# A change to a kernel

A Trainium2 kernel in raw Bass. Each change is traced through the code before it is run; then its result is given, and at the end why.

## The inputs

From the reference program:

~~~python
D_MODEL = 1024
BATCH = 1
SEQ = 1024
DEPTH = 2
CHUNK = 64
N_META = 16
N_A_LAYERS = DEPTH // 2
N_B_LAYERS = DEPTH - N_A_LAYERS
GDN_HEADS = 8
GDN_HEAD_DIM = 128
GDN_WIDTH = GDN_HEADS * GDN_HEAD_DIM
CONV_WIDTH = 4
SB_HEADS = 16
SB_HEAD_DIM = 64
SB_WIDTH = SB_HEADS * SB_HEAD_DIM
SB_BLOCK = 128
D_FF = -(-(8 * D_MODEL) // (3 * 256)) * 256
GDN_IN_COLS = 4 * GDN_WIDTH + 2 * GDN_HEADS
EPS = 1e-6
kernel_name = "yoco_gdn_stickbreaking_hybrid"
_drawn_inputs = setup_inputs
def setup_inputs(seed: int = 0) -> dict:
    key = jax.random.key(seed)
    ks = jax.random.split(key, 20)
    f32 = jnp.float32
    dense = lambda k, shape, fan_in: jax.random.normal(k, shape, f32) * (fan_in ** -0.5)
    gain = lambda k, shape: 1.0 + 0.02 * jax.random.normal(k, shape, f32)
    dt = jnp.exp(jax.random.uniform(ks[5], (N_A_LAYERS, GDN_HEADS), f32, math.log(1e-3), math.log(1e-1)))
    return {
        "x": jax.random.normal(ks[0], (BATCH, SEQ, D_MODEL), f32),
        "meta_tokens": jax.random.normal(ks[1], (N_META, D_MODEL), f32),
        "gdn_norm_g": gain(ks[2], (N_A_LAYERS, D_MODEL)),
        "gdn_w_in": dense(ks[3], (N_A_LAYERS, D_MODEL, GDN_IN_COLS), D_MODEL),
        "gdn_conv_w": dense(ks[4], (N_A_LAYERS, CONV_WIDTH, 3 * GDN_WIDTH), CONV_WIDTH),
        "gdn_a_log": jnp.log(jax.random.uniform(ks[6], (N_A_LAYERS, GDN_HEADS), f32, 1.0, 16.0)),
        "gdn_dt_bias": dt + jnp.log(-jnp.expm1(-dt)),
        "gdn_onorm_g": gain(ks[7], (N_A_LAYERS, GDN_HEAD_DIM)),
        "gdn_w_out": dense(ks[8], (N_A_LAYERS, GDN_WIDTH, D_MODEL), GDN_WIDTH),
        "kv_norm_g": gain(ks[9], (D_MODEL,)),
        "w_kv": dense(ks[10], (D_MODEL, 2 * SB_WIDTH), D_MODEL),
        "sb_norm_g": gain(ks[11], (N_B_LAYERS, D_MODEL)),
        "sb_w_q": dense(ks[12], (N_B_LAYERS, D_MODEL, SB_WIDTH), D_MODEL),
        "sb_w_o": dense(ks[13], (N_B_LAYERS, SB_WIDTH, D_MODEL), SB_WIDTH),
        "ffn_norm_g": gain(ks[14], (DEPTH, D_MODEL)),
        "ffn_w_gate_up": dense(ks[15], (DEPTH, D_MODEL, 2 * D_FF), D_MODEL),
        "ffn_w_down": dense(ks[16], (DEPTH, D_FF, D_MODEL), D_FF),
        "final_norm_g": gain(ks[17], (D_MODEL,)),
    }
def setup_inputs(seed=0):
    import zlib
    import numpy as np
    out = dict(_drawn_inputs(seed))
    spreads = {}
    factors = {'gdn_onorm_g': 4.438,
     'kv_norm_g': 5.395,
     'sb_norm_g': 8.0,
     'ffn_norm_g': 3.021,
     'final_norm_g': 2.872}
    for name, (base, spread) in spreads.items():
        noise = np.random.default_rng([zlib.crc32(name.encode()), seed]).standard_normal(out[name].shape)
        drawn = base * np.exp(spread * noise) if base else spread * noise
        out[name] = __import__('jax').numpy.asarray(drawn.astype(out[name].dtype))
    for name, factor in factors.items():
        out[name] = (out[name] * factor).astype(out[name].dtype)
    return out
~~~

## The kernel

This version passes the check below. Parts that the changes do not touch are left out, as marked.

~~~python
import concourse.bass as bass
from concourse import mybir
from contextlib import ExitStack
F32 = mybir.dt.float32
F32R = mybir.dt.float32r
BF16 = mybir.dt.bfloat16
ALU = mybir.AluOpType
ACT = mybir.ActivationFunctionType
D = 1024
KT = D // 128
SEQ = 1024
META = 16
L = SEQ + META
# ... lines 14 to 17 left out
NC = L // C
# ... lines 19 to 23 left out
QB = SEQ // 128
PAIRS = 8
ALL_CH = [(0, 348), (348, 346), (694, 346)]
SEQ_CH = [(META, 512), (META + 512, 512)]
SEQ_NCH = [(META + 256 * i, 256) for i in range(4)]
# ... lines 29 to 49 left out
    rest = C - full * 2 * b
    return ([(0, full, 2 * b)] if full else []) + ([(full * 2 * b, 1, rest)] if rest else [])
CONSTS = 5 + sum(3 if w > 1 << v else 1 for v in range(LEVELS) for _, _, w in level_blocks(1 << v))
def pair_groups():
    gs = [("V", 0, 0, 4, "act"), ("V", 0, 4, 4, "act"), ("V", 0, 8, 1, "act")]
    for u in range(2 * QB):
        i = u % QB
        gs.append(("W", u, 0, min(4, i + 1), "act"))
# ... lines 58 to 64 stand in the diff
def copied(n, engine):
    return sum(g[4] == engine for g in GROUPS[:n])
Z0 = (3 * 512, 0)
def group_numbers(kind, u=0):
    return [n for n, g in enumerate(GROUPS) if g[0] == kind and g[1] == u]
def down_banks(nch):
    return list(range(2 * nch, 8)) + list(range(nch, 2 * nch))
def trunk(nc, x, meta_tokens, gdn_norm_g, gdn_w_in, gdn_conv_w, gdn_a_log, gdn_dt_bias, gdn_onorm_g,
          gdn_w_out, kv_norm_g, w_kv, sb_norm_g, sb_w_q, sb_w_o, ffn_norm_g, ffn_w_gate_up,
          ffn_w_down, final_norm_g, out):
    ds = bass.ds
    s_in = nc.dram_tensor("s_in", (NC, 128, 32 * C), F32).ap()
    s_kv = nc.dram_tensor("s_kv", (16, 128, L), F32).ap()
    s_q = nc.dram_tensor("s_q", (8, 128, SEQ), F32).ap()
# ... lines 79 to 87 left out
    with ctx:
        def sem(name):
            return ctx.enter_context(nc.semaphore(name))
        def keep(name, shape, dt=F32):
            return ctx.enter_context(nc.sbuf_tensor(name, shape, dt))
        hT = keep("hT", [128, KT, L])
        XH = keep("XH", [128, KT, L], F32R)
        XL = keep("XL", [128, KT, L], F32R)
# ... lines 96 to 110 left out
        with ExitStack() as a:
# ... lines 112 to 120 left out
            with ExitStack() as b:
                cin = b.enter_context(nc.sbuf_tensor("cin", [128, L + 3], F32))
                cac = b.enter_context(nc.sbuf_tensor("cac", [128, L], F32))
                obuf = b.enter_context(nc.sbuf_tensor("obuf", [128, 2, L], F32))
            with ExitStack() as b:
                gact = b.enter_context(nc.sbuf_tensor("gact", [128, L], F32))
                aact = b.enter_context(nc.sbuf_tensor("aact", [128, L], F32))
                AH = b.enter_context(nc.sbuf_tensor("AH", [128, 2, L], F32R))
                AL = b.enter_context(nc.sbuf_tensor("AL", [128, 2, L], F32R))
# ... lines 130 to 133 left out
        with ExitStack() as a:
# ... lines 135 to 142 left out
            B = [{n: core(f"{n}{g}", s) for n, s in [
# ... lines 144 to 146 left out
                ("X", [C, GW]), ("V", [C, 512]), ("K", [C, 512]), ("Kd", [C, 512]),
                ("Ke", [C, 512]), ("u", [C, 512]), ("S", [128, 512]),
                ("o", [128, GW]), ("kdx", [C, HG])]} for g in range(2)]
            for b in B:
                b["tg"], b["WT"], b["on"] = b["X"], b["dec"], b["Qd"]
        with ExitStack() as a:
            def att(name, shape, dt=F32):
                return a.enter_context(nc.sbuf_tensor(name, shape, dt))
            kraw = [att(f"kraw{i}", [128, L]) for i in range(2)]
            qraw = [att(f"qraw{i}", [128, SEQ]) for i in range(2)]
            KH = [att(f"KH{i}", [128, L], F32R) for i in range(2)]
            KL = [att(f"KL{i}", [128, L], F32R) for i in range(2)]
            QS = [att(f"QS{i}", [128, SEQ], F32R) for i in range(2)]
            vT = att("vT", [128, L])
            Vt = att("Vt", [128, 9, 128])
            kp = [att(f"kp{i}", [128, L]) for i in range(2)]
            sg = [att(f"sg{i}", [128, L]) for i in range(2)]
            Pr = [att(f"Pr{i}", [128, L + 1]) for i in range(2)]
# ... lines 165 to 171 stand in the diff
        raw_in = [sem(f"raw_in{s}") for s in range(6)]
        w_hi = sem("w_hi")
        w_lo = sem("w_lo")
        mm_chunk = sem("mm_chunk")
        taken = sem("taken")
        d_mm = sem("d_mm")
        d_add = sem("d_add")
        sq_r, ss_r, r_r, xn_r, xh_r, xl_r = (sem(n) for n in (
            "sq_r", "ss_r", "r_r", "xn_r", "xh_r", "xl_r"))
        ssln, cin0, c_dt = sem("ssln"), sem("cin0"), sem("c_dt")
        x_in, p_in, cst, cst2, x_tr, x_cpa, x_cpv, p_tr, p_cp = (sem(n) for n in (
            "x_in", "p_in", "cst", "cst2", "x_tr", "x_cpa", "x_cpv", "p_tr", "p_cp"))
        ab_in, ab_h, ab_l, ab_mm, ab_cp, sml = (sem(n) for n in (
            "ab_in", "ab_h", "ab_l", "ab_mm", "ab_cp", "sml"))
        conv = sem("conv")
        ob = sem("ob")
        stored = [sem("stored0"), sem("stored1")]
        silu_g, act_a, act_h, act_l = (sem(n) for n in ("silu_g", "act_a", "act_h", "act_l"))
        o_tr, o_cpa, o_cpv, o_out = sem("o_tr"), sem("o_cpa"), sem("o_cpv"), [sem("o_out0"), sem("o_out1")]
# ... lines 191 to 194 left out
            NORMS[name] = (chs, n0, col)
            n0 += len(chs)
        XL0 = {n: NORMS[n][1] for n in NORMS}
        def xn_needed(norm, ph, ch):
            return XL0[norm] + (ch + 1) * (len(NORMS[norm][0]) // ph.nch)
        cs = {}
        for n in ("sq tg ss gb rn eg kn dm qd dmm dec kk tr att nt0 kt kde nt lt u1 t1p t1 x xc tu u "
                  "wt wtc up us op sp sm2 snew oc osq oss orn on1 on2 oh ol").split():
# ... lines 203 to 210 stand in the diff
            w = {P_GO: w_go, P_KV: w_kvv, P_Q: w_q, P_O: w_o}[ph]
            return w[:, :, ds(j * 128, 128)]
        def slot3(t):
            return t[:, :].rearrange("p (k n) -> p k n", k=KT)
        def ffn_jobs(layer, g, last=False):
            gu, dn = w_gu[layer], w_dn[layer]
            col = g * 256
            return [gu[:, :, ds(FF + col, 128)], gu[:, :, ds(col + 128, 128)],
                    gu[:, :, ds(FF + col + 128, 128)],
                    None if last else gu[:, :, ds(col + 256, 128)], (dn, g * 2), (dn, g * 2 + 1)]
        @block.sync
        def _(sp):
# ... lines 223 to 228 left out
            sp.dma_start(xin[0:META, 8, :], meta_tokens).then_inc(x_in, 16)
# ... lines 230 to 236 left out
            with sp.Fori(0, GH - 1) as h:
                for s in range(4):
                    sp.wait_ge(w_lo, h * 4 + s + 1)
                    sp.dma_start(slot3(raw[s]), w_in[:, :, ds(h * 128 + s * D + 128, 128)]).then_inc(raw_in[s], 16)
# ... lines 241 to 245 left out
            with sp.Fori(0, NC) as c:
                for g in range(2):
                    sp.wait_ge(cs["kn"][g], c)
                    sp.wait_ge(cs["sq"][g], c)
                    sp.wait_ge(cs["tr"][g], c)
                sp.dma_start(Xc[:, :, :], s_in[ds(c, 1), :, 0:24 * C].rearrange("a p (t j) -> p (a t) j", j=C)).then_inc(c_load, 16)
                for g in range(2):
                    sp.wait_ge(cs["on2"][g], c)
                sp.dma_start(Gt[:, :, :], s_in[ds(c, 1), :, 24 * C:32 * C].rearrange("a p (t j) -> p (a t) j", j=C)).then_inc(c_gate, 16)
            for g in range(2):
                sp.wait_ge(cs["ol"][g], NC)
# ... lines 257 to 264 left out
            def ffn(ph, layer):
                sp.wait_ge(w_lo, ph.job0)
                sp.dma_start(slot3(raw[0]), w_gu[layer][:, :, 0:128]).then_inc(raw_in[0], 16)
                def group(g, first, last):
                    for i, src in enumerate(ffn_jobs(layer, g, last)):
                        if src is None:
                            continue
                        s = (1 + i - (last and i > 3)) % 6
                        if not (first and s):
                            sp.wait_ge(w_lo, g * 6 + (ph.job0 + 1 + i - (last and i > 3) - 5))
                        dst = raw[s]
                        if isinstance(src, tuple):
                            sp.dma_start(dst[:, :], src[0][ds(src[1], 1)].rearrange("a p n -> p (a n)")).then_inc(raw_in[s], 16)
                        else:
                            sp.dma_start(slot3(dst), src).then_inc(raw_in[s], 16)
                group(0, True, False)
                with sp.Fori(1, FG - 1) as g:
                    group(g, False, False)
                group(FG - 1, False, True)
# ... lines 284 to 290 left out
            def load_head(j, b):
                for half in range(2):
                    rows = slice(64 * half, 64 * half + 64)
                    sp.dma_start(kraw[b][rows, :], s_kv[ds(j, 1), 64 * b:64 * b + 64].rearrange("a p n -> p (a n)")).then_inc(t_load[b], 16)
                    sp.dma_start(qraw[b][rows, :], s_q[ds(j, 1), 64 * b:64 * b + 64].rearrange("a p n -> p (a n)")).then_inc(t_load[b], 16)
            def load_v(j):
                sp.dma_start(vT[:, :], s_kv[ds(j + 8, 1)].rearrange("a p n -> p (a n)")).then_inc(t_vload, 16)
            load_head(0, 0)
            load_v(0)
            load_head(0, 1)
            with sp.Fori(0, PAIRS - 1) as i:
                sp.wait_ge(t_lo, i * 4 + 2)
                load_head(i + 1, 0)
                sp.wait_ge(t_tr, i * NGR + 3)
# ... lines 305 to 311 stand in the diff
                sp.wait_ge(o_cpa, t + 1)
                sp.wait_ge(o_cpv, t + 1)
                sp.dma_start(out[0, t * 128:(t + 1) * 128, :], fo[:, t % 2, :]).then_inc(o_out[t % 2], 16)
            for b in range(2):
                sp.wait_ge(o_out[b], 16 * QB // 2)
            for b in range(2):
                sp.wait_ge(stored[b], 16 * 28)
        @block.gpsimd
        def _(pool):
# ... lines 321 to 359 left out
            with pool.Fori(0, GH) as h:
# ... lines 361 to 370 left out
            with pool.Fori(0, NC) as c:
# ... lines 372 to 377 left out
                pool.tensor_copy(cur[:, :], sm[:, ds(c, 1), :].rearrange("p a n -> p (a n)")).then_inc(c_cur, 1)
                pool.wait_ge(c_load, c * 16 + 16)
                pool.wait_ge(c_cur, c + 1)
                for g in range(2):
# ... lines 382 to 385 left out
                    pool.tensor_tensor(b["sq"][:, :, :].rearrange("p w (h j) -> p w h j", h=HG), src, src,
                                       ALU.mult).then_inc(cs["sq"][g], 1)
                    pool.wait_ge(cs["gb"][g], c)
                    pool.tensor_tensor(b["tg"][:, :].rearrange("p (h j) -> p h j", h=HG),
                                       tri[:, :].unsqueeze(1).broadcast_to([C, HG, C]),
                                       cur[:, 32 + HG * g:32 + HG * g + HG].unsqueeze(2).broadcast_to([C, HG, C]),
                                       ALU.mult).then_inc(cs["tg"][g], 1)
# ... lines 393 to 398 left out
                for g in range(2):
# ... lines 400 to 402 left out
                    pool.tensor_tensor(nt3, nt3, cur[:, 8 + HG * g:8 + HG * g + HG].unsqueeze(2).broadcast_to([C, HG, C]),
                                       ALU.mult).then_inc(cs["nt"][g], 1)
                for v in range(LEVELS):
                    for g in range(2):
# ... lines 407 to 415 left out
                        pool.tensor_tensor(b["LT"][:, v % LTB, :].rearrange("p (h j) -> p h j", h=HG),
                                           b["NT"][:, :].rearrange("p (h j) -> p h j", h=HG),
                                           lvl[:, v, :].unsqueeze(1).broadcast_to([C, HG, C]),
                                           ALU.mult).then_inc(cs["lt"][g], 1)
                        if v == 2:
# ... lines 421 to 423 left out
                            pool.tensor_tensor(b["Kd"][:, :].rearrange("p (h d) -> p h d", h=HG), k3,
                                               b["kdx"][:, :].unsqueeze(2).broadcast_to([C, HG, 128]),
                                               ALU.mult).then_inc(cs["kde"][g], 1)
                            pool.tensor_tensor(b["Ke"][:, :].rearrange("p (h d) -> p h d", h=HG), k3,
                                               cur[:, 24 + HG * g:24 + HG * g + HG].unsqueeze(2).broadcast_to([C, HG, 128]),
                                               ALU.mult).then_inc(cs["kde"][g], 1)
                for g in range(2):
# ... lines 431 to 434 left out
                    pool.tensor_tensor(s3, s3, egl.broadcast_to([128, HG, 128]), ALU.mult).then_inc(cs["sm2"][g], 1)
                for g in range(2):
                    b = B[g]
                    pool.wait_ge(cs["oc"][g], c + 1)
                    pool.tensor_tensor(b["sq"][:, 0, :], b["o"][:, :], b["o"][:, :], ALU.mult).then_inc(cs["osq"][g], 1)
            for g in range(2):
                pool.wait_ge(cs["ol"][g], NC)
            with pool.Fori(0, 4) as i:
                for s in range(4):
                    pool.wait_ge(taken, i * 12 + (TAKEN0[P_KV] + 3 * (s + 1)))
                    pool.dma_start(s_kv[ds(i * 4 + s, 1)].rearrange("a p n -> p (a n)"), obuf[:, s % 2, :]).then_inc(stored[s % 2], 16)
            with pool.Fori(0, 2) as i:
                for s in range(4):
                    pool.wait_ge(taken, i * 8 + (TAKEN0[P_Q] + 2 * (s + 1)))
                    pool.dma_start(s_q[ds(i * 4 + s, 1)].rearrange("a p n -> p (a n)"), obuf[:, s % 2, 0:SEQ]).then_inc(stored[s % 2], 16)
            for b in range(2):
                pool.wait_ge(stored[b], 16 * 28)
# ... lines 452 to 479 stand in the diff
                act.wait_ge(raw_in[s], count)
                act.activation(WH[s][:, :], raw[s][:, :], ACT.Copy).then_inc(w_hi, 1)
            def norm(name, h_ready):
                chs, n0, _ = NORMS[name]
                for j, (t0, n) in enumerate(chs):
                    h_ready(act, j)
                    act.wait_ge(ss_r, n0 + j)
# ... lines 487 to 491 left out
                    act.activation(r, PS[:, j, 0:n], ACT.Ln, bias=epsc[:, 0:1], scale=1.0 / D).then_inc(ssln, 1)
                    act.wait_ge(ssln, n0 + j + 1)
                    act.activation(r, r, ACT.Exp, scale=-0.5).then_inc(r_r, 1)
                    act.wait_ge(xn_r, n0 + j + 1)
                    if name != "fin":
                        act.activation(XH[:, :, t0:t0 + n], xnb[:, :, 0:n], ACT.Copy).then_inc(xh_r, 1)
            for t in range(9):
                n = META if t == 8 else 128
                t0 = 0 if t == 8 else META + 128 * t
                act.wait_ge(x_tr, 2 * t + 1)
                act.activation(hT[:, 0:4, t0:t0 + n],
                               PS[:, 2 * (t % 3), :].rearrange("p (k n) -> p k n", k=4)[:, :, 0:n], ACT.Copy).then_inc(x_cpa, 1)
# ... lines 504 to 506 left out
            act.activation(wabH[:, :, :], wab[:, :, :], ACT.Copy).then_inc(ab_h, 1)
            for s in range(4):
                hi(s, 16)
            act.wait_ge(xl_r, 3)
            def in_job(h, s, last):
                b = s % 2
                for ch, (t0, n) in enumerate(ALL_CH):
                    act.wait_ge(mm_chunk, h * 12 + (3 * s + ch + 1))
                    src = PS[:, 3 * b + ch, 0:n]
                    if s < 3:
                        act.activation(cin[:, 3 + t0:3 + t0 + n], src, ACT.Copy).then_inc(taken, 1)
# ... lines 518 to 521 left out
                if not last:
                    hi(s, h * 16 + 32)
# ... lines 524 to 527 left out
            with act.Fori(0, GH - 1) as h:
# ... lines 529 to 534 left out
            act.activation(t80[1][:, :, :], t80[1][:, :, :], ACT.Exp, scale=-1.0).then_inc(sml, 1)
            act.activation(t80[2][:, :, :], ab[:, :, 8:16], ACT.Exp, scale=-1.0).then_inc(sml, 1)
# ... lines 537 to 540 left out
            act.activation(sm[:, :, 0:8], PS[0:C, 7, 0:8 * NC].rearrange("p (c h) -> p c h", h=8), ACT.Copy).then_inc(sml, 1)
            act.wait_ge(sml, 14)
            act.activation(t80[3][:, :, :], sm[:, :, 0:8], ACT.Exp).then_inc(sml, 1)
            with act.Fori(0, NC) as c:
                for g in range(2):
# ... lines 546 to 550 left out
                    act.activation(b["rr"][:, :, :], b["rr"][:, :, :], ACT.Exp, scale=-0.5).then_inc(cs["rn"][g], 1)
# ... lines 552 to 559 left out
                for g in range(2):
                    b = B[g]
                    act.wait_ge(cs["tr"][g], c + 1)
                    act.activation(b["K"][:, :], PS[0:C, 4 * g + 2, :], ACT.Copy)
                    act.activation(b["V"][:, :], PS[0:C, 4 * g + 3, :], ACT.Copy).then_inc(cs["kt"][g], 1)
                for v in range(LEVELS - 1):
                    for g in range(2):
                        b = B[g]
                        act.wait_ge(cs["x"][g], c * (LEVELS - 1) + v + 1)
                        act.activation(b["X"][:, :], PS[0:C, 4 * g + 1, 0:GW], ACT.Copy).then_inc(cs["xc"][g], 1)
                for g in range(2):
                    b = B[g]
                    act.wait_ge(cs["wt"][g], c + 1)
                    act.activation(b["WT"][:, :], PS[:, 4 * g, 0:GW], ACT.Copy).then_inc(cs["wtc"][g], 1)
                for g in range(2):
                    b = B[g]
                    act.wait_ge(cs["op"][g], c + 1)
                    act.activation(b["o"][:, :], PS[:, 4 * g + 2, 0:GW], ACT.Copy).then_inc(cs["oc"][g], 1)
                for g in range(2):
                    b = B[g]
                    act.wait_ge(cs["oss"][g], c + 1)
                    act.activation(b["rr"][:, 0, :], PS[:, 4 * g, 0:GW], ACT.Ln, bias=epsc[:, 0:1], scale=1.0 / GD).then_inc(cs["orn"][g], 1)
                    act.wait_ge(cs["orn"][g], c * 2 + 1)
                    act.activation(b["rr"][:, 0, :], b["rr"][:, 0, :], ACT.Exp, scale=-0.5).then_inc(cs["orn"][g], 1)
                for g in range(2):
                    b = B[g]
                    act.wait_ge(cs["on2"][g], c + 1)
                    act.activation(XH[:, HG * g:HG * g + HG, ds(c * C, C)],
                                   b["on"][:, :].rearrange("p (h j) -> p h j", h=HG), ACT.Copy).then_inc(cs["oh"][g], 1)
            for g in range(2):
                act.wait_ge(cs["ol"][g], NC)
# ... lines 591 to 598 left out
            def ffn(ph, layer, name, h_ready):
                nch, chs = ph.nch, ph.chunks
                t00 = chs[0][0]
                W = chs[-1][0] + chs[-1][1] - t00
# ... lines 603 to 605 left out
                def activate(g, t):
# ... lines 607 to 613 left out
                    act.activation(AH[:, t, 0:W], aact[:, 0:W], ACT.Copy).then_inc(act_h, 1)
                def body(g, nxt):
                    activate(g, 0)
                    activate(g, 1)
                    if nxt:
                        for s in (1, 2, 3, 4):
                            act.wait_ge(mm_chunk, g * (4 * nch) + (ph.mm0 + nch * (s + 1)))
                            hi(s, g * 16 + 16 * (ph.slot0[s] + 2))
                        act.wait_ge(d_mm, g * DU + (d0 + DU))
                        hi(5, g * 16 + 16 * (ph.slot0[5] + 2))
                    if nxt == 1:
                        hi(0, g * 16 + 16 * (ph.slot0[0] + 3))
                act.wait_ge(mm_chunk, ph.mm0)
                hi(0, 16 * (ph.slot0[0] + 1))
                norm(name, h_ready)
                for s in range(1, 6):
                    hi(s, 16 * (ph.slot0[s] + 1))
                act.wait_ge(mm_chunk, ph.mm0 + nch)
                hi(0, 16 * (ph.slot0[0] + 2))
                act.wait_ge(xl_r, XL0[name] + len(NORMS[name][0]))
                with act.Fori(0, FG - 2) as g:
# ... lines 635 to 641 left out
            def project(ph, name, tiles0):
                act.wait_ge(xl_r, XL0[name] + len(NORMS[name][0]))
                for l in range(ph.jobs):
                    b = l % 2
                    act.wait_ge(stored[b], 16 * ((tiles0 + l) // 2))
                    for ch, (t0, n) in enumerate(ph.chunks):
                        o0 = t0 - ph.chunks[0][0]
                        act.wait_ge(mm_chunk, ph.mm0 + ph.nch * l + ch + 1)
                        act.activation(obuf[:, b, o0:o0 + n], PS[:, ph.nch * b + ch, 0:n], ACT.Copy).then_inc(taken, 1)
                    next_split(ph, l)
            first_splits(P_KV)
            act.wait_ge(d_mm, 24 * FG)
            norm("kv", lambda e, j: e.wait_ge(d_add, 24 * (FG - 1) + 8 * (j + 1)))
            project(P_KV, "kv", 32)
            first_splits(P_Q)
            for b in range(2):
                act.wait_ge(stored[b], 16 * 24)
# ... lines 659 to 681 stand in the diff
                dst = Vt if kind == "V" else wT[u % 2]
                act.activation(dst[0:rows, k0:k0 + nb, :], src[0:rows], ACT.Copy).then_inc(t_ca, 1)
            def split_head(j, b):
                act.wait_ge(t_load[b], j * 64 + 64)
                act.activation(KH[b][:, :], kraw[b][:, :], ACT.Copy).then_inc(t_hi, 1)
                act.activation(QS[b][:, :], qraw[b][:, :], ACT.Copy).then_inc(t_hi, 1)
            def pair(j, last):
# ... lines 689 to 699 stand in the diff
                        split_head(j + 1, 0)
                if not last:
                    split_head(j + 1, 1)
                head_out(j, 1)
                for n in group_numbers("O"):
                    copy_group(j, n)
            def head_out(j, b):
                free(act, t_pv, j * 16 + (8 * b + 8))
                act.activation(ot[:, :, 64 * b:64 * b + 64], PS[:, 7, :].rearrange("p (i d) -> p i d", d=64), ACT.Copy).then_inc(t_o, 1)
# ... lines 709 to 719 stand in the diff
            ffn(P_F1, 1, "f1", lambda e, j: e.wait_ge(taken, TAKEN0[P_O] + P_O.mm))
            act.wait_ge(d_mm, 24 * FG + 16 * FG)
            norm("fin", lambda e, j: e.wait_ge(d_add, 24 * FG + 16 * (FG - 1) + 8 * (j // 2 + 1)))
            for t in range(QB):
                act.wait_ge(o_tr, 2 * t + 1)
                if t >= 2:
                    act.wait_ge(o_out[t % 2], 16 * (t // 2))
                act.activation(fo[:, t % 2, 0:512], PS[:, 4 + 2 * (t % 2), :], ACT.Copy).then_inc(o_cpa, 1)
        @block.vector
        def _(dve):
            own = {"n": 0}
            def norm(name):
                chs, n0, col = NORMS[name]
                for j, (t0, n) in enumerate(chs):
# ... lines 734 to 737 left out
                    if name == "fin":
                        for m in range(KT):
                            dst = hT[:, m, t0:t0 + n]
                            x_ = dve.scalar_tensor_tensor(dst, hT[:, m, t0:t0 + n], pvec[:, col + m:col + m + 1],
                                                          rs[:, (n0 + j) % 2, 0:n], ALU.mult, ALU.mult)
                        x_.then_inc(xn_r, 1)
                        continue
                    for m in range(KT):
                        x_ = dve.scalar_tensor_tensor(xnb[:, m, 0:n], hT[:, m, t0:t0 + n], pvec[:, col + m:col + m + 1],
                                                      rs[:, (n0 + j) % 2, 0:n], ALU.mult, ALU.mult)
# ... lines 748 to 750 left out
                    dve.tensor_tensor(XL[:, :, t0:t0 + n], xnb[:, :, 0:n], XH[:, :, t0:t0 + n].bitcast(F32),
                                      ALU.subtract).then_inc(xl_r, 1)
            def lo(s, count):
                dve.wait_ge(w_hi, count)
                dve.tensor_tensor(WL[s][:, :], raw[s][:, :], WH[s][:, :].bitcast(F32), ALU.subtract).then_inc(w_lo, 1)
            for t in range(9):
                n = META if t == 8 else 128
                t0 = 0 if t == 8 else META + 128 * t
# ... lines 759 to 767 left out
            dve.tensor_tensor(wabL[:, :, :], wab[:, :, :], wabH[:, :, :].bitcast(F32), ALU.subtract).then_inc(ab_l, 1)
# ... lines 769 to 800 left out
            dve.scalar_tensor_tensor(t80[1][:, :, :], t80[0][:, :, :], -1.0, t80[0][:, :, :], ALU.mult, ALU.max).then_inc(sml, 1)
# ... lines 802 to 807 left out
            dve.scalar_tensor_tensor(sm[:, :, 32:40], t80[0][:, :, :], -1.0, alog[:, :].unsqueeze(1).broadcast_to([C, NC, 8]),
                                     ALU.mult, ALU.mult).then_inc(sml, 1)
            dve.reciprocal(sm[:, :, 16:24], t80[2][:, :, :]).then_inc(sml, 1)
            dve.wait_ge(sml, 11)
            dve.tensor_scalar(sm[:, :, 8:16], sm[:, :, 16:24], -1.0, None, ALU.mult).then_inc(sml, 1)
            dve.wait_ge(sml, 15)
            dve.tensor_scalar(sm[:, :, 24:32], t80[3][:, :, :], -1.0, None, ALU.mult).then_inc(sml, 1)
            with dve.Fori(0, NC) as c:
                dve.wait_ge(c_cur, c + 1)
                dve.wait_ge(c_load, c * 16 + 16)
                for g in range(2):
# ... lines 819 to 827 left out
                    dve.tensor_tensor(b["kdx"][:, :].unsqueeze(2), gb[:, :, C - 1:C], gj, ALU.subtract).then_inc(cs["dm"][g], 1)
                    dve.wait_ge(cs["rn"][g], c * 2 + 2)
                    dve.tensor_tensor(b["KQ"][:, 0, :], k3, b["rr"][:, 1, :], ALU.mult)
                    dve.scalar_tensor_tensor(b["KQ"][:, 1, :], q3, GD ** -0.5, b["rr"][:, 0, :], ALU.mult, ALU.mult).then_inc(cs["kn"][g], 1)
                    dve.wait_ge(cs["kn"][g], c + 1)
                    dve.wait_ge(cs["eg"][g], c + 1)
                    dve.tensor_tensor(b["Qd"][:, :], b["KQ"][:, 1, :], b["EG"][:, :], ALU.mult).then_inc(cs["qd"][g], 1)
                for g in range(2):
# ... lines 836 to 839 left out
                    dve.tensor_tensor(b["NT"][:, :], PS[0:C, 4 * g, 0:GW], b["dec"][0:C, :], ALU.mult).then_inc(cs["nt0"][g], 1)
                    dve.tensor_tensor(b["attn"][:, :], PS[0:C, 4 * g + 1, 0:GW], b["dec"][0:C, :], ALU.mult).then_inc(cs["att"][g], 1)
# ... lines 842 to 860 left out
                for g in range(2):
                    b = B[g]
                    dve.wait_ge(cs["up"][g], c + 1)
                    dve.tensor_tensor(b["u"][:, :].rearrange("p (h d) -> p h d", h=HG),
                                      PS[0:C, 4 * g + 1, :].rearrange("p (h d) -> p h d", h=HG),
                                      cur[:, 16 + HG * g:16 + HG * g + HG].unsqueeze(2).broadcast_to([C, HG, 128]),
                                      ALU.mult).then_inc(cs["us"][g], 1)
# ... lines 868 to 871 left out
                    dve.tensor_tensor(b["S"][:, :], PS[:, 4 * g + 3, :], b["S"][:, :], ALU.add).then_inc(cs["snew"][g], 1)
                dve.wait_ge(c_gate, c * 16 + 16)
                for g in range(2):
# ... lines 875 to 877 left out
                    dve.tensor_tensor(b["on"][:, :], b["o"][:, :], b["rr"][:, 0, :], ALU.mult).then_inc(cs["on1"][g], 1)
                    dve.wait_ge(cs["on1"][g], c + 1)
                    dve.scalar_tensor_tensor(b["on"][:, :], b["on"][:, :], pvec[:, ON:ON + 1],
                                             Gt[:, HG * g:HG * g + HG, :].rearrange("p h j -> p (h j)"),
                                             ALU.mult, ALU.mult).then_inc(cs["on2"][g], 1)
                for g in range(2):
                    b = B[g]
                    dve.wait_ge(cs["on2"][g], c + 1)
                    dve.wait_ge(cs["oh"][g], c + 1)
                    dst = slice(HG * g, HG * g + HG)
                    dve.tensor_tensor(XL[:, dst, ds(c * C, C)], v3(b["on"][:, :]),
                                      XH[:, dst, ds(c * C, C)].bitcast(F32), ALU.subtract).then_inc(cs["ol"][g], 1)
# ... lines 890 to 899 left out
            def ffn(ph, layer):
                nch, chs = ph.nch, ph.chunks
                t00 = chs[0][0]
                W = chs[-1][0] + chs[-1][1] - t00
# ... lines 904 to 911 left out
                lo(0, ph.job0 + 7)
                def tile(g, t):
                    for ch, (t0, n) in enumerate(chs):
# ... lines 915 to 920 left out
                        dve.tensor_tensor(aact[:, o], PS[:, nch + ch, 0:n], gact[:, o], ALU.mult).then_inc(act_a, 1)
                    dve.wait_ge(act_h, g * 2 + (t + 1 + 2 * FG * layer))
                    dve.wait_ge(act_a, g * (2 * nch) + (a0 + nch * (t + 1)))
                    dve.tensor_tensor(AL[:, t, 0:W], aact[:, 0:W], AH[:, t, 0:W].bitcast(F32), ALU.subtract).then_inc(act_l, 1)
                def body(g, nxt):
# ... lines 926 to 928 left out
                    if nxt:
                        for k, s in enumerate((1, 2, 3, 4)):
                            lo(s, g * 6 + (j + k + 1))
# ... lines 932 to 939 left out
                    if nxt:
                        lo(5, g * 6 + (j + 5))
                    if nxt == 1:
                        lo(0, g * 6 + (j + 6))
                with dve.Fori(0, FG - 2) as g:
# ... lines 945 to 947 left out
            for g in range(2):
                dve.wait_ge(cs["ol"][g], NC)
            add_phase(P_GO)
            ffn(P_F0, 0)
            for s in range(4):
                lo(s, P_KV.job0 + s + 1)
            norm("kv")
            for l in range(P_KV.jobs - 4):
                lo(l % 4, P_KV.job0 + l + 5)
            for s in range(4):
                lo(s, P_Q.job0 + s + 1)
            norm("sb")
            for l in range(P_Q.jobs - 4):
# ... lines 961 to 967 stand in the diff
                    if engine != "dve":
                        continue
                    rows = META if k0 == 8 else 128
                    dve.wait_ge(t_tr, j * NGR + (n + 1))
# ... lines 972 to 992 stand in the diff
            for t in range(QB):
                dve.wait_ge(o_tr, 2 * t + 2)
                if t >= 2:
                    dve.wait_ge(o_out[t % 2], 16 * (t // 2))
                dve.tensor_copy(fo[:, t % 2, 512:1024], PS[:, 5 + 2 * (t % 2), :]).then_inc(o_cpv, 1)
        @block.tensor
        def _(pe):
            def norm(name):
                chs, n0, _ = NORMS[name]
                for j, (t0, n) in enumerate(chs):
# ... lines 1003 to 1006 left out
            def chunk(s, bank, t0, n):
                for k in range(KT):
                    wh, wl = WH[s][:, 128 * k:128 * k + 128], WL[s][:, 128 * k:128 * k + 128]
                    xh, xl = XH[:, k, t0:t0 + n], XL[:, k, t0:t0 + n]
                    pe.matmul(PS[:, bank, 0:n], wl, xh, start=(k == 0), stop=False)
                    pe.matmul(PS[:, bank, 0:n], wh, xl, start=False, stop=False)
                    m = pe.matmul(PS[:, bank, 0:n], wh, xh, start=False, stop=(k == KT - 1))
# ... lines 1014 to 1016 left out
            for t in range(9):
                n = META if t == 8 else 128
# ... lines 1019 to 1036 left out
            for c in range(NC):
                for k in range(KT):
                    xh, xl = XH[:, k, c * C:(c + 1) * C], XL[:, k, c * C:(c + 1) * C]
# ... lines 1040 to 1059 left out
            with pe.Fori(0, NC) as c:
# ... lines 1061 to 1070 left out
                for g in range(2):
# ... lines 1072 to 1085 left out
                    m.then_inc(cs["tr"][g], 1)
# ... lines 1087 to 1093 left out
                for v in range(LEVELS - 1):
                    for g in range(2):
                        b, p0 = B[g], 4 * g
                        if v == 0:
                            pe.wait_ge(cs["t1"][g], c + 1)
                            pe.wait_ge(cs["u1"][g], c + 1)
                            pe.wait_ge(cs["att"][g], c + 1)
# ... lines 1101 to 1117 left out
                for g in range(2):
# ... lines 1119 to 1123 left out
                    m.then_inc(cs["wt"][g], 1)
# ... lines 1125 to 1149 left out
            for g in range(2):
                pe.wait_ge(cs["ol"][g], NC)
# ... lines 1152 to 1162 left out
            def ffn(ph, layer, name):
# ... lines 1164 to 1188 left out
                def body(g, last):
                    j = ph.job0 + 1
                    for k, (s, bank0) in enumerate(((1, nch), (2, 0), (3, nch), (4, 0))):
                        if k == 3 and last:
# ... lines 1193 to 1202 left out
                        for ch, (t0, n) in enumerate(chs):
                            chunk(s, bank0 + ch, t0, n)
                    if last:
# ... lines 1206 to 1210 left out
                with pe.Fori(0, FG - 1) as g:
# ... lines 1212 to 1220 left out
            PSf = PS[:, :, :].rearrange("p b n -> p (b n)")
            pe.wait_ge(taken, TAKEN0[P_O])
            def scores(j, u):
                h, i, b = u // QB % 2, u % QB, u % 2
                n, q = META + 128 * (i + 1), QS[h][:, 128 * i:128 * i + 128]
                if i == 0:
                    pe.wait_ge(t_lo, j * 4 + (2 * (u // QB) + 2))
                if u >= 2:
                    pe.wait_ge(t_sg, j * 16 + (u - 1))
                for c0 in range(0, n, 512):
                    c1 = min(c0 + 512, n)
                    m0 = max(c0, n - 128)
                    z = PSf[:, Z0[b] + c0:Z0[b] + c1]
                    pe.matmul(z, q, KL[h][:, c0:c1], start=True, stop=False)
                    m = pe.matmul(z, q, KH[h][:, c0:c1], start=False, stop=m0 >= c1)
                    if m0 < c1:
                        m = pe.matmul(PSf[:, Z0[b] + m0:Z0[b] + c1], identb[:, :], maskb[:, m0 - n + 128:c1 - n + 128],
                                      start=False, stop=True)
                m.then_inc(t_z, 1)
            def group(j, n):
                kind, u, k0, nb, _ = GROUPS[n]
                if n < 2:
                    free(pe, t_ca, j * copied(NGR, "act"))
                elif GROUPS[n - 2][4] == "act":
                    free(pe, t_ca, j * copied(NGR, "act") + copied(n - 1, "act"))
                else:
                    pe.wait_ge(t_cd, j * copied(NGR, "dve") + copied(n - 1, "dve"))
                for k in range(k0, k0 + nb):
                    r0, rn = (0, META) if k == 8 else (META + 128 * k, 128)
                    src = {"V": vT[:, r0:r0 + rn], "W": wt[u % 2][:, r0:r0 + rn], "O": ot[:, min(k, 7), :]}[kind]
                    if kind == "O":
                        rn = 128
                    m = pe.transpose(PS[0:rn, 5 + n % 2, 128 * (k - k0):128 * (k - k0) + 128], src, ident[:, :])
                m.then_inc(t_tr, 1)
            def weigh(j, u):
                i, h = u % QB, u // QB
                gs = group_numbers("W", u)
                for n in gs:
                    _, _, k0, nb, engine = GROUPS[n]
                    if engine == "act":
                        free(pe, t_ca, j * copied(NGR, "act") + copied(n + 1, "act"))
                    else:
                        pe.wait_ge(t_cd, j * copied(NGR, "dve") + copied(n + 1, "dve"))
                    if u == QB and n == gs[0]:
                        pe.wait_ge(t_o, j * 2 + 1)
                    for k in range(k0, k0 + nb):
                        rn = META if k == 8 else 128
                        m = pe.matmul(PS[:, 7, 64 * i:64 * i + 64], wT[u % 2][0:rn, k, :], Vt[0:rn, k, 64 * h:64 * h + 64],
                                      start=(k == 0), stop=(n == gs[-1]))
                m.then_inc(t_pv, 1)
            def pair(j, last):
                pe.wait_ge(t_vload, j * 16 + 16)
# ... lines 1273 to 1284 stand in the diff
                weigh(j, 2 * QB - 1)
                pe.wait_ge(t_o, j * 2 + 2)
                for n in group_numbers("O"):
                    group(j, n)
            pe.sem_inc(t_pv, 1)
            scores(0, 0)
            scores(0, 1)
# ... lines 1292 to 1298 stand in the diff
            norm("fin")
            for t in range(QB):
                if t == 0:
                    pe.wait_ge(d_add, 24 * FG + 16 * FG)
                pe.wait_ge(xn_r, XL0["fin"] + t // 2 + 1)
                if t >= 2:
                    pe.wait_ge(o_cpa, t - 1)
                    pe.wait_ge(o_cpv, t - 1)
                for half in range(2):
                    for k in range(4):
                        m = pe.transpose(PS[:, 4 + 2 * (t % 2) + half, 128 * k:128 * k + 128],
                                         hT[:, 4 * half + k, META + 128 * t:META + 128 * t + 128], ident[:, :])
# ... lines 1311 to 1314 left out
def kernel(**inputs):
# ... lines 1316 to 1325 left out
    out = nc.dram_tensor("out_0", (1, SEQ, D), _mybir.dt.float32, kind="ExternalOutput").ap()
# ... lines 1327 to 1329 left out
~~~

## The check

Each version is built for the chip and then run in the instruction-level simulator with its race detector on. The run must end, and the outputs must be finite and agree with the reference within bounds. A version can fail by a data race, a semaphore race, a deadlock, NaN or inf, wrong values, a read of memory that it has not written, or a refusal by the build. The simulator fills memory that was never written with NaN and refuses most reads of bytes that still belong to an earlier tile.

## Change 1, to the kernel above

~~~diff
--- before.py
+++ after.py
@@ -58,7 +58,7 @@
         if i > 3:
             gs.append(("W", u, 4, i - 3, "dve"))
         gs.append(("W", u, 8, 1, "dve"))
-    return gs + [("O", 0, 0, 3, "act"), ("O", 0, 3, 3, "act"), ("O", 0, 6, 2, "act")]
+    return gs + [("O", 0, 0, 3, "dve"), ("O", 0, 3, 3, "dve"), ("O", 0, 6, 2, "dve")]
 GROUPS = pair_groups()
 NGR = len(GROUPS)
 assert NGR % 2 == 0
@@ -165,7 +165,6 @@
             wt = [att(f"wt{i}", [128, L]) for i in range(2)]
             wT = [att(f"wT{i}", [128, 9, 128]) for i in range(2)]
             ot = att("ot", [128, QB, 128])
-            oT = att("oT", [128, SEQ])
         with ExitStack() as a:
             fo = a.enter_context(nc.sbuf_tensor("fo", [128, 2, D], F32))
         PS = ctx.enter_context(nc.psum_tensor("PS", [128, 8, 512], F32))
@@ -203,8 +202,8 @@
             cs[n] = [sem(f"c_{n}{g}") for g in range(2)]
         c_load, c_gate, c_cur, c_s0 = sem("c_load"), sem("c_gate"), sem("c_cur"), sem("c_s0")
         t_load = [sem("t_load0"), sem("t_load1")]
-        (t_vload, t_hi, t_lo, t_z, t_kp, t_sg, t_p, t_w, t_tr, t_ca, t_cd, t_pv, t_o, t_oh, t_ol, t_one) = (
-            sem(f"t_{n}") for n in "vload hi lo z kp sg p w tr ca cd pv o oh ol one".split())
+        (t_vload, t_hi, t_lo, t_z, t_kp, t_sg, t_p, t_w, t_tr, t_ca, t_cd, t_pv, t_o, t_oh, t_one) = (
+            sem(f"t_{n}") for n in "vload hi lo z kp sg p w tr ca cd pv o oh one".split())
         def free(eng, s, n):
             eng.wait_ge(s, n + 1)
         def weights_of(ph, j, layer=0):
@@ -305,7 +304,7 @@
                 load_v(i + 1)
                 sp.wait_ge(t_lo, i * 4 + 4)
                 load_head(i + 1, 1)
-            free(sp, t_ol, PAIRS)
+            sp.wait_ge(t_cd, PAIRS * copied(NGR, "dve"))
             plain(P_O)
             ffn(P_F1, 1)
             for t in range(QB):
@@ -452,28 +451,14 @@
             pool.wait_ge(mm_chunk, P_O.mm0)
             for b in range(2):
                 pool.memset(Pr[b][:, L:L + 1], 1.0).then_inc(t_one, 1)
-            def split_head(j, b):
-                pool.wait_ge(t_hi, j * 4 + (2 * b + 2))
-                pool.tensor_tensor(KL[b][:, :], kraw[b][:, :], KH[b][:, :].bitcast(F32), ALU.subtract).then_inc(t_lo, 1)
-                pool.wait_ge(t_lo, j * 4 + (2 * b + 1))
-                pool.tensor_tensor(QS[b][64:128, :], qraw[b][64:128, :], QS[b][64:128, :].bitcast(F32),
-                                   ALU.subtract).then_inc(t_lo, 1)
-                pool.wait_ge(t_lo, j * 4 + (2 * b + 2))
-            def result(j):
-                xh, xl = (X[:, ds(j, 1), META:L].rearrange("p a n -> p (a n)") for X in (XH, XL))
-                free(pool, t_ca, (j + 1) * copied(NGR, "act"))
-                pool.wait_ge(t_one, 2)
-                pool.tensor_copy(xh, oT[:, :]).then_inc(t_oh, 1)
-                pool.wait_ge(t_oh, j + 1)
-                pool.tensor_tensor(xl, oT[:, :], xh.bitcast(F32), ALU.subtract).then_inc(t_ol, 1)
-            pool.sem_inc(t_ol, 1)
-            split_head(0, 0)
-            split_head(0, 1)
-            with pool.Fori(0, PAIRS - 1) as i:
-                split_head(i + 1, 0)
-                split_head(i + 1, 1)
-                result(i)
-            result(PAIRS - 1)
+            pool.sem_inc(t_w, 1)
+            with pool.Fori(0, PAIRS) as j:
+                for u in range(2 * QB):
+                    b, n = u % 2, META + 128 * (u % QB + 1)
+                    free(pool, t_p, j * 16 + (u + 1))
+                    pool.wait_ge(t_sg, j * 16 + (u + 1))
+                    pool.wait_ge(t_tr, j * NGR + (group_numbers("W", u - 2)[-1] + 1 if u >= 2 else 1))
+                    pool.tensor_tensor(wt[b][:, 0:n], Pr[b][:, L - n + 1:L + 1], sg[b][:, 0:n], ALU.mult).then_inc(t_w, 1)
         @block.scalar
         def _(act):
             def hi(s, count):
@@ -659,23 +644,25 @@
             norm("sb", lambda e, j: None)
             project(P_Q, "sb", 48)
             PSf = PS[:, :, :].rearrange("p b n -> p (b n)")
-            def sigmoids(j, u):
-                i, b = u % QB, u % 2
-                n = META + 128 * (i + 1)
-                z = PSf[:, Z0[b]:Z0[b] + n]
+            def keep_part(j, u):
+                b, n = u % 2, META + 128 * (u % QB + 1)
                 act.wait_ge(t_z, j * 16 + (u + 1))
-                free(act, t_p, j * 16 + max(u - 1, 0))
-                act.activation(kp[b][:, 0:n], z, ACT.Sigmoid, scale=-0.125).then_inc(t_kp, 1)
-                free(act, t_w, j * 16 + max(u - 1, 0))
-                act.activation(sg[b][:, 0:n], z, ACT.Sigmoid, scale=0.125).then_inc(t_sg, 1)
+                if u >= 2:
+                    free(act, t_p, j * 16 + (u - 1))
+                act.activation(kp[b][:, 0:n], PSf[:, Z0[b]:Z0[b] + n], ACT.Sigmoid, scale=-0.125).then_inc(t_kp, 1)
+            def take_part(j, u):
+                b, n = u % 2, META + 128 * (u % QB + 1)
+                if u >= 2:
+                    free(act, t_w, j * 16 + (u - 1))
+                act.activation(sg[b][:, 0:n], PSf[:, Z0[b]:Z0[b] + n], ACT.Sigmoid, scale=0.125).then_inc(t_sg, 1)
             def copy_group(j, n):
                 kind, u, k0, nb, _ = GROUPS[n]
                 src = PS[:, 5 + n % 2, 0:128 * nb].rearrange("p (k n) -> p k n", n=128)
                 rows = META if k0 == 8 else 128
                 act.wait_ge(t_tr, j * NGR + (n + 1))
                 if kind == "O":
-                    free(act, t_ol, j)
-                    act.activation(oT[:, 128 * k0:128 * (k0 + nb)], PS[:, 5 + n % 2, 0:128 * nb], ACT.Copy).then_inc(t_ca, 1)
+                    act.activation(XH[:, ds(j, 1), META + 128 * k0:META + 128 * (k0 + nb)].rearrange("p a n -> p (a n)"),
+                                   PS[:, 5 + n % 2, 0:128 * nb], ACT.Copy).then_inc(t_oh, 1)
                     return
                 if kind == "W":
                     free(act, t_pv, j * 16 + max(u - 1, 0))
@@ -689,11 +676,14 @@
                 for n in group_numbers("V"):
                     copy_group(j, n)
                 for u in range(2 * QB):
-                    if not (last and u == 2 * QB - 1):
-                        sigmoids(j, u + 1)
+                    ahead = not (last and u + 2 >= 2 * QB)
+                    if ahead:
+                        keep_part(j, u + 2)
                     for n in group_numbers("W", u):
                         if GROUPS[n][4] == "act":
                             copy_group(j, n)
+                    if ahead:
+                        take_part(j, u + 2)
                     if u == QB:
                         head_out(j, 0)
                     if u == QB + 1 and not last:
@@ -709,11 +699,12 @@
             act.sem_inc(t_ca, 1)
             split_head(0, 0)
             split_head(0, 1)
-            sigmoids(0, 0)
+            for u in range(2):
+                keep_part(0, u)
+                take_part(0, u)
             with act.Fori(0, PAIRS - 1) as j:
                 pair(j, False)
             pair(PAIRS - 1, True)
-            free(act, t_ol, PAIRS)
             first_splits(P_O)
             for l in range(P_O.jobs):
                 next_split(P_O, l)
@@ -961,7 +952,11 @@
                 lo(l % 4, P_Q.job0 + l + 5)
             dve.wait_ge(t_one, 2)
             dve.sem_inc(t_p, 1)
-            dve.sem_inc(t_w, 1)
+            def split_head(j, b):
+                dve.wait_ge(t_hi, j * 4 + (2 * b + 2))
+                dve.tensor_tensor(KL[b][:, :], kraw[b][:, :], KH[b][:, :].bitcast(F32), ALU.subtract).then_inc(t_lo, 1)
+                dve.tensor_tensor(QS[b][64:128, :], qraw[b][64:128, :], QS[b][64:128, :].bitcast(F32),
+                                  ALU.subtract).then_inc(t_lo, 1)
             def copy_groups(j, u):
                 for n in group_numbers("W", u):
                     _, _, k0, nb, engine = GROUPS[n]
@@ -972,21 +967,30 @@
                     free(dve, t_pv, j * 16 + max(u - 1, 0))
                     dve.tensor_copy(wT[u % 2][0:rows, k0:k0 + nb, :],
                                     PS[0:rows, 5 + n % 2, 0:128 * nb].rearrange("p (k n) -> p k n", n=128)).then_inc(t_cd, 1)
-            with dve.Fori(0, PAIRS) as j:
+            def pair(j, last):
                 for u in range(2 * QB):
-                    i, b = u % QB, u % 2
-                    n = META + 128 * (i + 1)
+                    b, n = u % 2, META + 128 * (u % QB + 1)
                     dve.wait_ge(t_kp, j * 16 + (u + 1))
-                    free(dve, t_w, j * 16 + u)
+                    free(dve, t_w, j * 16 + max(u - 1, 0))
                     dve.tensor_tensor_scan(Pr[b][:, L - n:L][:, ::-1], kp[b][:, 0:n][:, ::-1], kp[b][:, 0:n][:, ::-1], 1.0,
                                            ALU.mult, ALU.bypass).then_inc(t_p, 1)
-                    free(dve, t_p, j * 16 + (u + 1))
-                    dve.wait_ge(t_sg, j * 16 + (u + 1))
-                    dve.wait_ge(t_tr, j * NGR + (group_numbers("W", u - 2)[-1] + 1 if u >= 2 else 1))
-                    dve.tensor_tensor(wt[b][:, 0:n], Pr[b][:, L - n + 1:L + 1], sg[b][:, 0:n], ALU.mult).then_inc(t_w, 1)
                     if u:
                         copy_groups(j, u - 1)
+                    if u == 1:
+                        split_head(j, 1)
+                    if u == QB + 2 and not last:
+                        split_head(j + 1, 0)
                 copy_groups(j, 2 * QB - 1)
+                for k, n in enumerate(group_numbers("O")):
+                    _, _, k0, nb, _ = GROUPS[n]
+                    xh, xl = (X[:, ds(j, 1), META + 128 * k0:META + 128 * (k0 + nb)].rearrange("p a n -> p (a n)")
+                              for X in (XH, XL))
+                    dve.wait_ge(t_oh, j * 3 + (k + 1))
+                    dve.tensor_tensor(xl, PS[:, 5 + n % 2, 0:128 * nb], xh.bitcast(F32), ALU.subtract).then_inc(t_cd, 1)
+            split_head(0, 0)
+            with dve.Fori(0, PAIRS - 1) as j:
+                pair(j, False)
+            pair(PAIRS - 1, True)
             add_phase(P_O)
             ffn(P_F1, 1)
             norm("fin")
@@ -1273,12 +1277,10 @@
                 for n in group_numbers("V"):
                     group(j, n)
                 for u in range(2 * QB):
-                    pe.wait_ge(t_w, j * 16 + (u + 2))
-                    ns = group_numbers("W", u)
-                    group(j, ns[0])
                     if not (last and u + 2 >= 2 * QB):
                         scores(j, u + 2)
-                    for n in ns[1:]:
+                    pe.wait_ge(t_w, j * 16 + (u + 2))
+                    for n in group_numbers("W", u):
                         group(j, n)
                     if u:
                         weigh(j, u - 1)
@@ -1292,7 +1294,7 @@
             with pe.Fori(0, PAIRS - 1) as j:
                 pair(j, False)
             pair(PAIRS - 1, True)
-            free(pe, t_ol, PAIRS)
+            pe.wait_ge(t_cd, PAIRS * copied(NGR, "dve"))
             dense(P_O, None)
             norm("f1")
             ffn(P_F1, 1, "f1")
~~~

### Trace

1. Hunks, in order.
 - GROUPS: the three "O" entries go from "act" to "dve", so `copied(NGR, ...)` changes for both engines.
 - SBUF: `oT` is dropped.
 - Semaphores: `t_ol` is dropped.
 - Sync: the end wait moves from `t_ol` to `t_cd`.
 - Pool: `split_head` and `result` go, and the `wt` multiply arrives, using `t_w`, `t_p`, `t_sg`, `t_tr`.
 - ACT: `sigmoids` splits into `keep_part` and `take_part`, running two tiles ahead. O groups are written from PS banks 5/6 into XH with `t_oh`.
 - DVE: gains `split_head` and the O subtract from PS banks 5/6 into XL, with `t_cd`. It loses the multiply.
 - PE: scores move before the W groups, and the end wait becomes `t_cd`.

2. Counts. V gives 3 act groups. For i = 0..3, W gives 1 act and 1 dve; for i = 4..7, 1 act and 2 dve. Two heads make 16 act and 24 dve. O gives 3 dve. So NGR = 46 (even), with 19 act and 27 dve per pair. `t_ca` gains 3 + 16 = 19 per pair, since an O copy returns after `t_oh`. `t_cd` gains 24 + 3 = 27. Both agree with `copied`, and the final wait of 8*27 = 216 is reached.

3. Is `t_w` consistent? `pool.sem_inc(t_w, 1)` gives 1, and multiply u brings it to 16j+u+2. PE waits `j * 16 + (u + 2)`, which is multiply u. The scan of u writes Pr[b] and waits 16j+max(u-1,0)+1; for u = 2 that is 16j+2, multiply 0, the last reader of that buffer. For u = 0 it is 16j+1, the whole previous pair. `take_part(j, 17)` waits 16j+17, multiply 15, which read sg[1]. Buffers sg and Pr are covered.

4. Is `t_p` consistent? DVE's `sem_inc` gives 1, and scan u gives 16j+u+2. Pool's `free(pool, t_p, j*16+(u+1))` waits 16j+u+2, its own scan. `keep_part(j, u)` waits 16j+u, scan u-2, before overwriting kp[b]. The first two calls start from an unused kp. `Pr[b][:, L]` is memset by Pool and DVE waits `t_one` 2, so the column read at index L is written.

5. Is a wt slot overwritten while PE transposes it? Pool waits `t_tr` for the last W group of u-2. For u < 2 it waits j*46+1, the first V transpose of this pair, later in PE order than all of the last pair's. That closes it.

6. Z areas: b = 0 starts at 1536, and its largest tile has i = 6, n = 912, ending at 2448, inside bank 4. b = 1 reaches 1040, bank 2. Banks 5 and 6 stay clear. `scores(j, u)` waits `t_sg` 16j+u-1, the sg of u-2, issued after its kp on the in-order ACT queue.

7. Does the moved `split_head` hang? DVE issues (0,0), then (j,1) at u = 1 and (j+1,0) at u = 10. `t_lo` reads 4j+2, 4j+4, 4j+6, matching `scores` at u = 8 (4j+4) and 16 (4j+6). ACT supplies (j+1,0) at u = 9, which needs only scan and multiply 9, and (j+1,1) after u = 15. `scores(j,8)` is issued at PE u = 6, after DVE u = 1 can finish. The KL and QS writes are disjoint, and ACT's rewrite of KH[0] comes after `t_z` for tile 11. No cycle appears.

8. W slots on banks 5/6: at u = 4 the third group reuses the bank of the first and waits for ACT's copy. ACT issues that after `keep_part(j, 6)`, which needs `scores(j, 6)`, now issued before the groups. DVE's copies of W(u) come after scan u+1, which needs only multiply u-1 and kp u+1. No cycle there either.

9. O groups within a pair: n = 43, 44, 45 on banks 6, 5, 6. Group 43 waits for the dve copy of 41, and 44 for that of 42. Group 45 sees `GROUPS[43][4] == "dve"` and waits `t_cd` 27j + copied(44,"dve") = 27j+25, the subtract of O group 43. Each subtract follows ACT's XH write through `t_oh` 3j+k+1, so both readers of 43 are done. The operands are legal: one PSUM input on DVE, with the other input and the output in SBUF.

10. Who protects groups 44 and 45 across the pair boundary? The next pair's groups 0 and 1 write banks 5 and 6. `group` says:
 `if n < 2: free(pe, t_ca, j * copied(NGR, "act"))`.
 The hunks leave this line alone. For j = 1 it waits `t_ca` >= 20. That is 1 + 19, reached when ACT has copied W(15) of pair 0. The last O reads formerly counted in `t_ca`; now ACT's O copy raises `t_oh` and DVE's subtract raises `t_cd`.

11. By hand at the boundary of pairs 0 and 1: `weigh(0, 15)` already required `t_ca` 20. PE issues 43, 44, then 45 once `t_cd` is 25. Next comes `pair(1)`: `wait_ge(t_vload, 32)`, then group 0 with a wait already met. Sync's `load_v(1)` comes after the loop's waits for `t_lo` 2 and `t_tr` 3, so that load hangs on nothing from the O groups. PE then transposes V into bank 5, where ACT's XH copy and DVE's subtract of group 44 may still be reading columns 0:384. Nothing PE has waited for includes `t_cd` 26 or `t_oh` 2. Group 1 does the same to bank 6 against group 45, with `t_cd` 27 unwaited.

12. Could another wait hide this? Between the O groups and group 0 the printed PE code has only the `t_vload` wait. Group 2 waits for ACT's copy of group 0, which is too late. PE writing while VectorE or ScalarE reads the same bank and quadrants is the collision that the Trainium skill's PSUM page names. Even without overlap in time, the read and the overwrite are unordered.

13. Other end points: sync, PE and the dense phase wait `t_cd` 216, covering XL and, through `t_oh`, XH. ACT's `first_splits` waits on `raw_in`, loaded after the sync wait. No fault is seen there.

14. Weighing: the semaphore arithmetic inside a pair holds and no deadlock or unwritten read was found. The fault is PE's first two V groups of pairs 1 to 7 overwriting banks 5 and 6 without ordering against the O reads by ACT and DVE. It is met at the first pair boundary, before any output can be compared. Wrong values would be a consequence, ranked behind the race. The forecast is a data race on PSUM.

Verdict before the run: it fails with a data race (chance of passing: 4 in 100).

### Result

The version failed with a data race.

~~~text
PsumBankConflict: PSUM bank conflict (core 0): PE WRITE(PS) and the earlier DVE READ(PS) both use PSUM bank 5, partitions 0-31, and nothing orders them: the earlier instruction is DVE instruction #1290 and engine PE is only synchronized with DVE instructions through #1289.
Prior Instruction I-3757 : DVE TensorTensor out=[dt.float32r@XL_set:R[DVE_tmp_3764][[8320, 128], [1, 384]]] in=[dt.float32@PS_set+2560:[[4096, 128], [1, 384]], dt.float32@XH_set:R[DVE_tmp_3762][[8320, 128], [1, 384]]] op=AluOpType.subtract  update:S[t_cd]++1
Current Instruction I-8752 :  PE Matmult wait:S[t_ca]>=R[PE_tmp_8749] out=[dt.float32@PS_set+2560:[[4096, 128], [1, 128]]] in=[dt.float32@ident_set:[[128, 128], [1, 128]], dt.float32@vT_set+16:[[1040, 128], [1, 128]]] start_tensor_calc=True stop_tensor_calc=True is_transpose=True tile_size=(128, 128) tile_position=(0, 0) 
~~~

## Trying a fix

Steps 10 and 11 found this fault. The DVE READ, instruction #1290, is group 44's 384-column subtract at `PS_set+2560`, bank 5; the PE Matmult reading `vT_set+16` is the next pair's group 0. PE is synchronized only through #1289, group 43's subtract, since for `n < 2` `group` waits on `t_ca` alone.

~~~diff
--- before.py
+++ after.py
@@ -1246,4 +1246,5 @@
                 if n < 2:
                     free(pe, t_ca, j * copied(NGR, "act"))
+                    pe.wait_ge(t_cd, j * copied(NGR, "dve"))
                 elif GROUPS[n - 2][4] == "act":
                     free(pe, t_ca, j * copied(NGR, "act") + copied(n - 1, "act"))
~~~

At pair j, `t_cd` 27j means that every earlier O subtract is done, and each follows ACT's copy through `t_oh`, so both readers of banks 5 and 6 are covered. For j = 0 the wait is for 0. The subtracts need only O groups that PE issued before, so no cycle arises. The remaining risk is a second fault that this early stop hid, in the moved splits, the Pool multiply or a left-out line; the recount found none. Chance of passing: 88 in 100.

The patched version passed the check.

The run confirms, in the simulator only since the patched version was not run on a chip, that the added `t_cd` wait clears the race and hangs nowhere. It is a cure that keeps the whole change, though group 0 now also waits for group 45's subtract on bank 6. The forecast's "need only O groups that PE issued before" is false: ACT's O copies also stand behind `split_head(j + 1, 1)` and its `t_load[1]`. No other printed place needs mending.

## Why change 1 failed

The rule is on the Trainium skill's PSUM page: accesses by two engines to one bank and quadrant must be ordered. Before the change the unchanged `t_ca` wait gave that order, since the O copies were counted in `t_ca`, 22 per pair, and ACT was their only PSUM reader. A chip can raise `PSUM_COLLISION` and return wrong data.

The trace in hindsight. Steps 10 and 11 decided it: the unchanged `t_ca` wait was followed to the O reads that it no longer counts. The recounts of 46 groups, 19 act, 27 dve and the final 216 hold.

Step 7 is false in "which needs only scan and multiply 9". ACT's `split_head(j + 1, 0)` also stands behind `t_z` for tile 11, the `t_tr` and `t_pv` waits of the W(9) copy, `head_out(j, 0)` and `t_load[0]`.

Step 8 is false for u = 15 in "DVE's copies of W(u) come after scan u+1": no scan 16 exists in a pair, and the copies of W(15) directly follow those of W(14). Its "needs only" also leaves out that scans 2 and 11 stand behind `split_head(j, 1)` and `split_head(j + 1, 0)` on DVE, which wait for `t_hi`.

The failing run settles the bank 5 overlap. The patched version's pass also settles, for the simulator, that the split order, the two-ahead sigmoids and the Pool multiply do not hang. The bank 6 overlap of group 1 was never reported by a run.

To carry over. When the readers of a rotating PSUM bank move to another engine or semaphore, recheck the wait of the first writer after the loop wraps, since an unchanged wait whose count shrinks still runs but no longer covers the last readers.
